# A change to a kernel

A Trainium2 kernel in Tile. Each change is traced through the code before it is run; then its result is given, and at the end why.

## The inputs

From the reference program:

~~~python
D_MODEL = 1024
BATCH = 1
SEQ = 512
DEPTH = 1
CHUNK = 64
MIX_WIDTH = D_MODEL
CONV_W = MIX_WIDTH // 2
LRU_W = MIX_WIDTH - CONV_W
N_CONV_HEADS = 8
N_LRU_HEADS = 8
CONV_HD = CONV_W // N_CONV_HEADS
LRU_HD = LRU_W // N_LRU_HEADS
SHORT_CONV_K = 3
LRU_CONV_K = 4
LRU_C = 8.0
N_IN = 3 * CONV_W + 2 * LRU_W
PEER_HEADS = 8
PEER_TOPK = 16
N_KEYS = 128
N_EXPERTS = N_KEYS * N_KEYS
PEER_DK = 128
PEER_DK_HALF = PEER_DK // 2
PEER_BLOCK = 128
EPS = 1e-6
Q_BLOCK = 128
A_HEADS = 8
A_HEAD_DIM = 64
A_WIDTH = A_HEADS * A_HEAD_DIM
B_HEADS = 8
B_Q_RANK = 256
B_KV_RANK = 128
B_NOPE = 64
B_ROPE = 32
B_V_DIM = 64
B_WIDTH = B_HEADS * B_V_DIM
ROPE_BASE = 10000.0
FFN_HIDDEN = 2816
NORM_EPS = 1e-6
NEG_INF = -1e30
IN_SIZES = (A_WIDTH, A_WIDTH, A_WIDTH, A_HEADS, B_Q_RANK, B_KV_RANK, B_ROPE, D_MODEL, D_MODEL)
IN_WIDTH = 3 * A_WIDTH + A_HEADS + B_Q_RANK + B_KV_RANK + B_ROPE + 2 * D_MODEL
_drawn_inputs = setup_inputs
def setup_inputs(seed=0):
    out = dict(first_inputs(seed))
    for name, value in second_inputs(seed + 1).items():
        if name != "x":
            out[name + "_2"] = value
    return out
def setup_inputs(seed=0):
    import zlib
    import numpy as np
    out = dict(_drawn_inputs(seed))
    spreads = {}
    factors = {'norm1_g': 4.772,
     'conv_b_b': 2.77,
     'b_r': 8.0,
     'b_i': 8.0,
     'gn_a': 8.0,
     'gn_b': 8.0,
     'norm2_g': 6.252,
     'norm_mix_g_2': 3.368,
     'q_a_norm_g_2': 8.0,
     'kv_a_norm_g_2': 8.0,
     'b_gate_2': 8.0,
     'norm_ffn_g_2': 6.956}
    for name, (base, spread) in spreads.items():
        noise = np.random.default_rng([zlib.crc32(name.encode()), seed]).standard_normal(out[name].shape)
        drawn = base * np.exp(spread * noise) if base else spread * noise
        out[name] = __import__('jax').numpy.asarray(drawn.astype(out[name].dtype))
    for name, factor in factors.items():
        out[name] = (out[name] * factor).astype(out[name].dtype)
    return out
~~~

## The kernel

This version passes the check below. Parts that the changes do not touch are left out, as marked.

~~~python
from contextlib import ExitStack
import numpy as np
import concourse.bass as bass
import concourse.tile as tile
from concourse import mybir
F32 = mybir.dt.float32
F32R = mybir.dt.float32r
F16 = mybir.dt.float16
I32 = mybir.dt.int32
U32 = mybir.dt.uint32
AF = mybir.ActivationFunctionType
ALU = mybir.AluOpType
AX = mybir.AxisListType
PSUM = bass.MemoryType.PSUM
DRAM = bass.MemoryType.DRAM
P = 128
T = 512
D = 1024
KT = D // P
TD = 384
RING = 22
SP = 66
U_EVERY = 3.5
G_EVERY = 4
W_ACT = 1.0
W_BOTH = 4.3
W_V = 1.9
LAST = 3
NE = 128
TB = 16
NTB = TD // TB
W_IN = (0, 1, 4, 5, 2, 3, 6, 7, 8, 9)
HEADS = {7: (0, 4, 5, 6, 7), 16: (1, 2), 19: (3,)}
GATE_A = (1, 4, 5, 7)
GATE_B = (1, 3, 5, 6)
EPS = 1e-6
NEG = -3.0e38
FF = 2816
FT = FF // P
ROWS = [16 // (a + 1) for a in range(16)]
STARTS = [sum(ROWS[:a]) for a in range(16)]
NCAND = sum(ROWS)
VECS = [("c", 8), ("b_ada", 48), ("norm1", 8), ("norm2", 8), ("final", 8), ("tap_a", 12), ("tap_b", 16),
# ... lines 44 to 46 left out
VOFF = {}
# ... lines 48 to 51 left out
NV = _o
class K:
    def __init__(self, tc, a, ctx):
        self.tc, self.nc, self.a, self.ctx = tc, tc.nc, a, ctx
    def pool(self, name, bufs=1, space=None, ctx=None, side=None):
        kw = {} if space is None else {"space": space}
        if side:
            kw["side"] = side
        if space is not DRAM:
            kw["reuse_waits"] = "tile"
        return (ctx or self.ctx).enter_context(self.tc.tile_pool(name=name, bufs=bufs, **kw))
    def v(self, name, i=0, n=1):
        o, w = VOFF[name]
        return self.vec[:, o + i:o + i + n]
    def after(self, ins, before):
        self.tc.add_manual_dep(ins.ins, before.ins.name, mybir.DependencyInfo(
            mybir.DependencyClass.NoSync, mybir.DependencyReason.SCHED_ONLY), reason="pace")
    def split(self, hi, lo, src, eng=None):
        self.nc.scalar.activation(hi, src, AF.Copy)
        (eng or self.nc.vector).tensor_tensor(lo, src, hi.bitcast(F32), op=ALU.subtract)
    def wload(self, src, cols):
        raw = self.rawp.tile([P, 2048], F32, name="raw")
        self.nc.sync.dma_start(raw[:, :cols], src)
        return raw
    def wsplit(self, raw, pool=None, name=None, bufs=2, eng=None):
        cols = raw.shape[1]
        if pool is None:
            hi = self.whp.tile([P, 1024], F32R, name="whi")
            lo = self.wlp.tile([P, 1024], F32R, name="wlo")
        else:
            hi, lo = [pool.tile([P, cols], F32R, name=name + x, bufs=bufs) for x in "hl"]
        self.split(hi[:, :cols], lo[:, :cols], raw, eng)
        return hi, lo
    def mm3(self, out, trip, start=True, stop=True):
        nc = self.nc
        n = len(trip)
        first = None
        for i, (wh, wl, xh, xl) in enumerate(trip):
            ins = nc.tensor.matmul(out, wh, xh, start=start and i == 0, stop=False)
            first = first or ins
            nc.tensor.matmul(out, wh, xl, start=False, stop=False)
            nc.tensor.matmul(out, wl, xh, start=False, stop=stop and i == n - 1)
        return first
    def proj(self, blocks, kt, xh, xl, fn, psp, nb=256, m=P, tag="mm", ntok=T, behind=(), pre=None, eng=None, order=None):
        n = 0
        xh, xl = [x if isinstance(x, list) else [x[:, k] for k in range(kt)] for x in (xh, xl)]
        for i, src in enumerate(blocks):
            raw = pre if i == 0 and pre is not None else self.wload(src, kt * nb)
            g = max(1, 1024 // nb)
            ws = []
            for k0 in range(0, kt, g):
                kn = min(g, kt - k0)
                h, l = self.wsplit(raw[:, k0 * nb:(k0 + kn) * nb], eng=eng)
                ws += [(h[:, i * nb:(i + 1) * nb], l[:, i * nb:(i + 1) * nb]) for i in range(kn)]
            for j in range(nb // m):
                ps = psp(n) if callable(psp) else psp.tile([P, T], F32, name="mm", tag=tag)
                s = slice(j * m, (j + 1) * m)
                first = self.mm3(ps[:m, :ntok], [(ws[k][0][:, s], ws[k][1][:, s], xh[k][:, :ntok], xl[k][:, :ntok])
                                                 for k in order or range(kt)])
                if n < len(behind):
                    self.after(first, behind[n])
                fn(n, ps)
                n += 1
    def stat(self, st, sq, first, last, tts=range(T // P)):
        nc = self.nc
        for tt in tts:
            ins = nc.tensor.matmul(st[:, tt:tt + 1], sq[:, tt * P:(tt + 1) * P], self.ones[:, :1],
                             start=first and tt == 0, stop=last and tt == tts[-1], skip_group_check=True)
        return ins
    def sumsq(self, st, n, src, acc, sq, eng=None):
        nc = self.nc
        sq = acc if n == 0 else sq
        nc.scalar.activation(sq, src, AF.Square)
        if 0 < n < KT - 1:
            (eng or nc.vector).tensor_tensor(acc, acc, sq, op=ALU.add)
        if n >= KT - 2:
            self.stat(st, acc if n < KT - 1 else sq, n == KT - 2, n == KT - 1)
    def rstd(self, out, st, n):
        nc = self.nc
        nc.vector.tensor_scalar(out, st, 1.0 / n, EPS, op0=ALU.mult, op1=ALU.add)
        nc.vector.reciprocal(out, out)
        nc.scalar.activation(out, out, AF.Sqrt)
    def bcast(self, out, tok, tts=range(T // P)):
        for tt in tts:
            ins = self.nc.tensor.transpose(out[:, tt * P:(tt + 1) * P], tok[:, tt:tt + 1].to_broadcast([P, P]),
                                           self.ident)
        return ins
    def build(self):
        nc, tc, a = self.nc, self.tc, self.a
        cp = self.pool("const")
        self.rawp = self.pool("raw", 3)
# ... lines 143 to 145 left out
        self.vec = cp.tile([P, NV], F32, name="vec")
        nc.sync.dma_start(self.vec, a["vec"])
        self.ones = cp.tile([P, P], F32, name="ones")
        nc.vector.memset(self.ones, 1.0)
        jp = cp.tile([P, P], I32, name="jp")
        nc.gpsimd.iota(jp, pattern=[[1, P]], base=0, channel_multiplier=-1)
        self.ident = cp.tile([P, P], F32, name="ident")
        nc.vector.tensor_scalar(self.ident, jp, 0.0, None, op0=ALU.is_equal)
        self.ada = cp.tile([P, 6, KT], F32, name="ada")
        self.A1 = cp.tile([P, KT], F32, name="A1")
        self.A2 = cp.tile([P, KT], F32, name="A2")
        dp = self.pool("x1d", 1, DRAM)
        self.x1d = dp.tile([P, KT, T], F32, name="x1d")
        self.csd = dp.tile([P, T], F32, name="csd")
        self.resd = dp.tile([P, KT, T], F32, name="resd")
        self.hh = hp.tile([P, KT, T], F32R, name="hh")
        self.hl = hp.tile([P, KT, T], F32R, name="hl")
        self.rt = cp.tile([P, 3, 4], F32, name="rt")
        self.fm = cp.tile([P, KT], F32, name="fm")
        nc.vector.tensor_tensor(self.fm, self.v("final", 0, 8), self.v("nmix", 0, 8), op=ALU.mult)
        self.h2g = cp.tile([P, D], F32, name="h2g")
        self.first()
        self.peer()
        self.second()
    def log1p(self, out, e, s, s2, acc):
        nc = self.nc
        nc.vector.tensor_scalar(acc, e, 2.0, None, op0=ALU.add)
        nc.vector.reciprocal(acc, acc)
        nc.vector.tensor_tensor(s, e, acc, op=ALU.mult)
        nc.vector.tensor_tensor(s2, s, s, op=ALU.mult)
        nc.vector.tensor_scalar(acc, s2, 2.0 / 17, 2.0 / 15, op0=ALU.mult, op1=ALU.add)
        for n in (13, 11, 9, 7, 5, 3, 1):
            nc.vector.tensor_tensor(acc, acc, s2, op=ALU.mult)
            nc.vector.tensor_scalar(acc, acc, 2.0 / n, None, op0=ALU.add)
        nc.vector.tensor_tensor(out, acc, s, op=ALU.mult)
    def first(self):
        nc, tc, a = self.nc, self.tc, self.a
        with ExitStack() as ctx:
            sp = self.pool("f1", 1, ctx=ctx)
            wk = self.pool("f2", 2, ctx=ctx)
            xres = self.pool("x0", 1, None, ctx, "right").tile([P, KT, T], F32, name="xres")
            psp = self.pool("fps", 3, PSUM, ctx)
            pst = self.pool("fst", 1, PSUM, ctx)
            psr = self.pool("fpr", 2, PSUM, ctx)
            hh, hl = self.hh, self.hl
            y = sp.tile([P, 8, T], F32, name="y")
            rg = sp.tile([P, 4, T], F32, name="rg")
            ig = sp.tile([P, 4, T], F32, name="ig")
            th = sp.tile([P, 4, T], F32, name="th")
            def ada_part(part, bufs=None):
                acc = wk.tile([P, D], F32, name="acc", bufs=1) if part else \
                    rg[:, :2].rearrange("p a t -> p (a t)")
                for q in range(4):
                    if bufs is None:
                        raw = (th, rg, ig)[(4 * part + q) % 3]
                    else:
                        raw = bufs[q] if q < len(bufs) else self.rawp.tile([P, 4, T], F32, name="raw")
                    raw = raw.rearrange("p a t -> p (a t)")
                    (nc.gpsimd if bufs is None else nc.sync).dma_start(
                        raw.rearrange("p (k n) -> p k n", k=2), a["w_ada"][part, :, 2 * q:2 * q + 2])
                    for k in range(2):
                        s = raw[:, k * D:(k + 1) * D]
                        sc = cact[:, 2 * q + k:2 * q + k + 1]
                        if bufs is None:
                            nc.scalar.activation(s if q or k else acc, s, AF.Copy, scale=sc)
                            if q or k:
                                nc.gpsimd.tensor_tensor(acc, acc, s, op=ALU.add)
                        elif q or k:
                            self.row = nc.vector.scalar_tensor_tensor(acc, s, sc, acc, op0=ALU.mult, op1=ALU.add)
                        else:
                            nc.vector.tensor_scalar(acc, s, sc, None, op0=ALU.mult)
                return lambda *order: ada_sum(part, acc, *order)
            def ada_sum(part, acc, order=None):
                ps = pst.tile([P, KT], F32, name="adp")
                for j0, j1 in ((0, 2), (2, KT)) if part == 0 else ((0, KT),):
                    for j in range(j0, j1):
                        ins = nc.tensor.matmul(ps[:, j:j + 1], acc[:, j * P:(j + 1) * P], self.ones[:, :1],
                                               start=True, stop=True)
                        if order and j == 0:
                            self.after(ins, order)
                    ins = nc.vector.tensor_tensor(self.ada[:, part, j0:j1], ps[:, j0:j1],
                                                  self.v("b_ada", part * 8 + j0, j1 - j0), op=ALU.add)
                    self.row = self.row if j0 else ins
            cact = sp.tile([P, KT], F32, name="cact")
            nc.scalar.activation(cact, self.v("c", 0, 8), AF.Silu)
            for k in range(0, KT, 4):
                nc.sync.dma_start(xres[:, k:k + 4], a["xT"][:, k:k + 4])
            ada_part(1, [y[:, :4], y[:, 4:], rg, ig])()
            nc.vector.scalar_tensor_tensor(self.A1, self.ada[:, 1], 1.0, self.v("norm1", 0, 8),
                                           op0=ALU.add, op1=ALU.mult)
            st = pst.tile([P, 4], F32, name="st")
            sacc = sp.tile([P, T], F32, name="sacc")
            for k in range(KT):
                self.sumsq(st, k, xres[:, k], sacc, wk.tile([P, T], F32, name="sq"), nc.gpsimd)
            rt = sp.tile([P, 4], F32, name="rt")
            self.rstd(rt, st, D)
            R1 = psr.tile([P, T], F32, name="R", tag="R")
# ... lines 243 to 256 left out
            pre = self.rawp.tile([P, 2048], F32, name="raw")
            first = nc.sync.dma_start(pre, a["w_in"][W_IN[0]])
            nl = sp.tile([P, 8, 4], F32, name="nl")
# ... lines 260 to 270 left out
            wrh = sp.tile([P, 8 * P], F32R, name="wrh")
            wrl = sp.tile([P, 8 * P], F32R, name="wrl")
            self.split(wrh, wrl, wri, nc.gpsimd)
            sel = sp.tile([P, 2], F32, name="sel")
# ... lines 275 to 278 left out
            def conv(out, xp, taps, n, bias=None):
                if bias is None:
                    nc.vector.tensor_scalar(out, xp[:, n - 1:n - 1 + T], taps[:, n - 1:n], None, op0=ALU.mult)
                else:
                    nc.vector.tensor_scalar(out, xp[:, n - 1:n - 1 + T], taps[:, n - 1:n], bias,
                                            op0=ALU.mult, op1=ALU.add)
                for k in range(n - 1):
                    nc.vector.scalar_tensor_tensor(out, xp[:, k:k + T], taps[:, k:k + 1], out,
                                                   op0=ALU.mult, op1=ALU.add)
            def zfn(n, ps):
                if n < 4:
                    xp = wk.tile([P, T + 3], F32, name="xp")
                    nc.vector.memset(xp[:, :3], 0.0)
                    nc.scalar.activation(xp[:, 3:], ps, AF.Copy)
                    xh = wk.tile([P, T], F32, name="xh")
                    conv(xh, xp, self.v("tap_b", 4 * n, 4), 4, self.v("conv_b", n))
                    xhh = wk.tile([P, T], F32R, name="xhh")
                    xhl = wk.tile([P, T], F32R, name="xhl")
                    self.split(xhh, xhl, xh)
                    for g, (dst, b) in enumerate(((rg, "b_r"), (ig, "b_i"))):
                        pr = psr.tile([P, T], F32, name="pr", tag="R")
                        w = slice((g * 4 + n) * P, (g * 4 + n + 1) * P)
                        self.mm3(pr, [(wrh[:, w], wrl[:, w], xhh, xhl)])
                        nc.scalar.activation(dst[:, n], pr, AF.Sigmoid, bias=self.v(b, n))
                    nc.vector.tensor_tensor(ig[:, n], ig[:, n], xh, op=ALU.mult)
                    if n == 3:
                        lru()
                elif n < 8:
                    ge = wk.tile([P, T], F32, name="ge")
                    nc.scalar.activation(ge, ps, AF.Gelu_apprx_tanh)
                    nc.vector.tensor_tensor(y[:, n], y[:, n], ge, op=ALU.mult)
                    if n in HEADS:
                        head_stats(HEADS[n])
                else:
                    c, w = divmod(n - 8, 3)
                    if w == 0:
                        gcs[c] = wk.tile([P, T], F32, name="gc")
                        nc.scalar.activation(gcs[c], ps, AF.Copy)
                    elif w == 1:
                        xp = wk.tile([P, T + 3], F32, name="xp")
                        nc.vector.memset(xp[:, :2], 0.0)
                        nc.vector.tensor_tensor(xp[:, 2:2 + T], gcs[c], ps, op=ALU.mult)
                        cv = wk.tile([P, T], F32, name="cv")
                        conv(cv, xp, self.v("tap_a", 3 * c, 3), 3)
                        gcs[c] = cv
                    else:
                        nc.vector.tensor_tensor(y[:, c], gcs[c], ps, op=ALU.mult)
                        if n in HEADS:
                            head_stats(HEADS[n])
            def lru():
# ... lines 329 to 332 left out
                for c in range(4):
                    a2 = wk.tile([P, T], F32, name="a2")
# ... lines 335 to 341 left out
            def head_stats(cs):
                n = len(cs)
                hs = pst.tile([P, n, 4, 2], F32, name="hs", tag="hs", bufs=1)
                for i, c in enumerate(cs):
                    sq = wk.tile([P, T], F32, name="sq")
                    nc.scalar.activation(sq, y[:, c], AF.Square)
                    for tt in range(4):
                        nc.tensor.matmul(hs[:, i, tt], sq[:, tt * P:(tt + 1) * P], sel, start=True, stop=True)
                r = wk.tile([P, n, 4, 2], F32, name="hr")
                self.rstd(r, hs, 64)
                for i, c in enumerate(cs):
                    rr = wk.tile([P, 4, 2, 64], F32, name="hrr")
                    nc.scalar.activation(rr, r[:, i, :, :, None].to_broadcast([P, 4, 2, 64]), AF.Copy)
                    R = psr.tile([P, T], F32, name="R", tag="R")
                    for tt in range(4):
                        nc.tensor.transpose(R[:, tt * P:(tt + 1) * P], rr[:, tt].rearrange("p h d -> p (h d)"),
                                            self.ident)
                    g = self.v("gn_a", c) if c < 4 else self.v("gn_b", c - 4)
                    nc.vector.scalar_tensor_tensor(y[:, c], y[:, c], g, R, op0=ALU.mult, op1=ALU.mult)
            for i in W_IN:
                self.proj([a["w_in"][i]], KT, hh, hl, lambda n, ps: zfn(2 * i + n, ps), psp,
                          pre=pre if i == W_IN[0] else None,
                          eng=nc.gpsimd if i in W_IN[:2] else None)
                if i == 1:
                    for part in (2, 4, 3):
                        ada_part(part)()
                    part5 = ada_part(5)
            nc.vector.scalar_tensor_tensor(self.A2, self.ada[:, 4], 1.0, self.v("norm2", 0, 8),
                                           op0=ALU.add, op1=ALU.mult)
            for c in range(KT):
                self.split(hh[:, c], hl[:, c], y[:, c])
            st2 = pst.tile([P, 4], F32, name="st2", tag="st")
            def ofn(n, ps):
                nc.vector.scalar_tensor_tensor(xres[:, n], ps, self.ada[:, 2, n:n + 1], xres[:, n],
                                               op0=ALU.mult, op1=ALU.add)
                self.sumsq(st2, n, xres[:, n], sacc, wk.tile([P, T], F32, name="sq"))
            self.proj([a["w_out"][i] for i in range(4)], KT, hh, hl, ofn, psp,
                      order=(4, 5, 6, 7, 0, 1, 2, 3))
            nc.sync.dma_start(self.x1d, xres)
            rt2 = sp.tile([P, 4], F32, name="rt2")
            self.rstd(rt2, st2, D)
            R2 = psr.tile([P, T], F32, name="R", tag="R")
            part5(self.bcast(R2, rt2))
            hg = th[:, :2].rearrange("p a (b t) -> p (a b) t", t=P)
            for k in range(KT):
                t = wk.tile([P, T], F32, name="t")
                nc.vector.scalar_tensor_tensor(t, xres[:, k], self.A2[:, k:k + 1], R2, op0=ALU.mult, op1=ALU.mult)
                b = self.ada[:, 3, k:k + 1]
                nc.scalar.activation(hh[:, k], t, AF.Identity, bias=b)
                nc.vector.scalar_tensor_tensor(hl[:, k], t, b, hh[:, k].bitcast(F32), op0=ALU.add, op1=ALU.subtract)
                if TD < T:
                    nc.vector.tensor_scalar(hg[:, k], t[:, TD:], b, None, op0=ALU.add)
                    if k % 4 == 3:
                        tp = psr.tile([P, T], F32, name="tp", tag="R")
                        for j in range(4):
                            nc.tensor.transpose(tp[:, j * P:(j + 1) * P], hg[:, k - 3 + j], self.ident)
                        nc.scalar.activation(self.h2g[:, (k - 3) * P:(k + 1) * P], tp, AF.Copy)
    def topk(self, tile_i, sc, tkp, consts, res):
        nc = self.nc
        stc, wtc, btc = consts
        s1 = tkp.tile([P, 16, 16], F32, name="s1")
        ix = tkp.tile([P, 16, 16], U32, name="ix")
# ... lines 404 to 418 left out
        cand = tkp.tile([P, 8, NCAND], F32, name="cand")
# ... lines 420 to 427 left out
        bv = tkp.tile([P, 8, 16], F32, name="bv")
        bp = tkp.tile([P, 8, 16], U32, name="bp")
# ... lines 430 to 441 left out
        e = tkp.tile([P, 16, 8], F32, name="e")
# ... lines 443 to 445 left out
        sm = tkp.tile([P, 8], F32, name="sm")
# ... lines 447 to 450 left out
        pos = tkp.tile([P, 16, 8], F16, name="pos")
        nc.vector.tensor_copy(pos, bp.rearrange("p h k -> p k h"))
        ij = tkp.tile([P, 2, 16, 8], F16, name="ij")
        nc.vector.tensor_copy(ij, ix.rearrange("p (h c) r -> p c r h", c=2))
        di = tkp.tile([P, 16, 8], F16, name="di")
# ... lines 456 to 459 left out
        ge = tkp.tile([P, 16, P], F16, name="ge")
        nc.vector.tensor_tensor(ge, pf[:, None, :].to_broadcast([P, 16, P]), stc, op=ALU.is_ge)
        m = tkp.tile([P, 16, P], F16, name="m")
        def tree(out):
            for n in (8, 4, 2):
                nc.vector.tensor_tensor(m[:, :n], m[:, :n], m[:, n:2 * n], op=ALU.add)
            nc.vector.tensor_tensor(out, m[:, 0], m[:, 1], op=ALU.add)
        def by_head(x):
            return x[:, :, None, :].to_broadcast([P, 16, 16, 8])
# ... lines 469 to 474 left out
        bb = tkp.tile([P, P], F16, name="bb")
# ... lines 476 to 483 left out
    def peer(self):
        nc, tc, a = self.nc, self.tc, self.a
        hh, hl = self.hh, self.hl
        NT = TD // P
        with ExitStack() as ctx:
            gd = self.pool("gdram", 1, DRAM, ctx)
            gdram = gd.tile([NTB, P, P, TB], F32, name="gdram")
# ... lines 491 to 496 left out
            def u_step(e, eng=None):
# ... lines 498 to 501 left out
                ps = pact.tile([P, TD], F32, name="act")
                self.mm3(ps, [(hi[:, k], lo[:, k], hh[:, k, :TD], hl[:, k, :TD]) for k in range(KT)])
                if e < SP:
                    r = pers.tile([P, TD], F32, name="sp", bufs=2)
                    nc.scalar.activation(r, ps, AF.Gelu)
                    nc.sync.dma_start(actd[e], r)
                else:
                    r = rp.tile([P, TD], F32, name="ring", bufs=RING)
                    nc.scalar.activation(r, ps, AF.Gelu)
                    ring[e] = r
            def act(e):
                if e >= SP:
                    return ring.pop(e)
                r = pers.tile([P, TD], F32, name="sp", bufs=2)
                nc.sync.dma_start(r, actd[e])
                return r
            gres = {n: pers.tile([P, P], F32, name="gr" + n) for n in "ijg"}
            gidx = pers.tile([P, P], I32, name="gidx")
            dots = pers.tile([P, P], F32, name="dots")
            grp = self.pool("grow", 3, ctx=ctx)
            coef = [None]
            acc = [None]
            def behind(ins):
                if coef[0] is not None:
                    self.after(ins, coef[0])
            def gather(n, k):
                row = grp.tile([P, D], F32, name="row")
                nc.gpsimd.indirect_dma_start(out=row, out_offset=None, in_=a[n],
                                             in_offset=bass.IndirectOffsetOnAxis(ap=gidx[:, k:k + 1], axis=0))
                return row
# ... lines 532 to 548 left out
            actd = gd.tile([max(SP, 1), P, TD], F32, name="actd")
            scd = gd.tile([T // P, P, 16 * P], F32, name="scd")
            with ExitStack() as pctx:
# ... lines 552 to 554 left out
                kh = kp.tile([P, 8, 256], F32R, name="kh")
                kl = kp.tile([P, 8, 256], F32R, name="kl")
                raw = self.wload(a["keys"], 2048)
                self.split(kh.rearrange("p a b -> p (a b)"), kl.rearrange("p a b -> p (a b)"), raw)
                qh = kp.tile([P, 8, T], F32R, name="qh")
                ql = kp.tile([P, 8, T], F32R, name="ql")
                def qfn(n, ps):
                    self.split(qh[:, n], ql[:, n], ps)
                self.proj([a["w_q"][i] for i in range(4)], KT, hh, hl, qfn, pps, tag="pps")
                tr = stp.tile([P, 4, T], F32, name="tr", tag="scst")
# ... lines 565 to 567 left out
                hpi = kp.tile([P, 1], F32, name="hpi")
# ... lines 569 to 571 left out
                for tt in reversed(range(T // P)):
                    s = slice(tt * P, (tt + 1) * P)
                    sc = stp.tile([P, 16 * P], F32, name="scst")
                    for hp in range(4):
                        ps = pps.tile([P, T], F32, name="scp", tag="pps")
# ... lines 577 to 582 left out
            with ExitStack() as pctx:
# ... lines 584 to 589 left out
                stc = kp.tile([P, 16, P], F16, name="stc")
                wtc = kp.tile([P, 16, P], F16, name="wtc")
                btc = kp.tile([P, 16, P], F16, name="btc")
# ... lines 593 to 596 left out
                io32 = kp.tile([P, P], I32, name="io32")
                nc.gpsimd.iota(io32, pattern=[[1, P]], base=0, channel_multiplier=0)
                iota4 = kp.tile([P, P, 4], F16, name="iota4")
                nc.vector.tensor_copy(iota4, io32[:, :, None].to_broadcast([P, P, 4]))
                def scores(tt):
                    sc = scp.tile([P, 16, P], F32, name="sc")
                    nc.sync.dma_start(sc.rearrange("p a b -> p (a b)"), scd[tt])
                    return sc
                def gates(tt, res):
                    pt = pps.tile([P, 3, P], F32, name="pt", tag="pps")
                    for n, x in enumerate("ijg"):
                        nc.tensor.transpose(pt[:, n], res[x], self.ident)
                    it = tkp.tile([P, 2, P], F16, name="it", bufs=2)
                    nc.vector.tensor_copy(it, pt[:, :2])
                    gs = tkp.tile([P, P], F32, name="gs", bufs=2)
                    nc.vector.tensor_scalar(gs, pt[:, 2], 2048.0, None, op0=ALU.mult)
                    gt = tkp.tile([P, 2, P], F16, name="gt", bufs=2)
# ... lines 614 to 616 left out
                    for b in range(P // TB):
                        stage = ohp.tile([P, P, TB], F32, name="stage")
                        for half in range(2):
                            t0 = b * TB + half * 8
                            def bc(x):
                                return x[:, t0:t0 + 8].rearrange("p (g t) -> p g t", t=4)[:, :, None, :] \
                                    .to_broadcast([P, 2, P, 4])
                            io = iota4[:, None].to_broadcast([P, 2, P, 4])
                            oj, oi, oa = [ohp.tile([P, 2, P, 4], F16, name=x) for x in ("oj", "oi", "oa")]
# ... lines 626 to 629 left out
                            for q in range(2):
                                ps = pgs.tile([P, 4, P], F32, name="pg")
# ... lines 632 to 639 left out
                def chain():
# ... lines 641 to 643 left out
                    for n, tt in enumerate(order):
                        res = gres if tt == NT else {n: tkp.tile([P, P], F32, name="tr" + n, bufs=2) for n in "ijg"}
# ... lines 646 to 650 left out
                        else:
                            gf = tkp.tile([P, P], F32, name="gf")
# ... lines 653 to 674 left out
            outs = [[pout.tile([P, 512], F32, name=f"po{tt}{d}") for tt in range(NT)] for d in range(2)]
            vraw = {}
            G = {}
            late = []
            def v_step(e):
# ... lines 680 to 682 left out
                if e % 8 == 0:
                    G[0] = vp.tile([P, NTB, 8, TB], F32, name="G")
                    nc.sync.dma_start(G[0], gdram[:, :, e:e + 8, :].rearrange("b j i t -> j b i t"))
                c = vp.tile([P, TD], F32, name="cf")
# ... lines 687 to 689 left out
                ch = vp.tile([P, TD], F32R, name="ch", bufs=LAST)
                cl = vp.tile([P, TD], F32R, name="cl", bufs=LAST)
                self.split(ch, cl, c)
                vh, vl = self.wsplit(vraw[0][:, z:z + D])
                def half(d):
                    w = slice(d * 512, (d + 1) * 512)
                    for tt in range(NT):
                        s = slice(tt * P, (tt + 1) * P)
                        self.mm3(outs[d][tt], [(ch[:, s], cl[:, s], vh[:, w], vl[:, w])],
                                 start=e == 0, stop=e == NE - 1)
# ... lines 700 to 704 left out
            acc[0] = epi.tile([P, D], F32, name="acc")
# ... lines 706 to 721 left out
            def evac(d):
                ot.clear()
                for tt in range(NT):
                    o = epi.tile([P, 512], F32, name="ot", bufs=2 * NT)
                    self.evac = nc.scalar.activation(o, outs[d][tt], AF.Copy)
                    ot.append(o)
                if TD < T:
                    ot.append(acc[0][:, d * 512:(d + 1) * 512])
            def turn(k):
                x1 = x2[k] = epi.tile([P, T], F32, name="x1", bufs=6)
                nc.sync.dma_start(x1, self.x1d[:, k])
                tp = pact.tile([P, T], F32, name="tpo", tag="act")
# ... lines 734 to 757 left out
        rest = two_pi
# ... lines 759 to 776 left out
    def attend(self, q, k, v, nq, scale, bias, out, row, pools):
        nc = self.nc
        wk, pss, pst, psv, unit = pools
        ph, pl = unit("ph").bitcast(F32R), unit("pl").bitcast(F32R)
        for qt in range(nq):
            n = (qt + 1) * P
            s = slice(qt * P, n)
            S = pss.tile([P, T], F32, name="S")
# ... lines 785 to 787 left out
            lg = wk.tile([P, T], F32, name="lg", bufs=5)
            sm = wk.tile([P, 4], F32, name="sm", bufs=5)
# ... lines 790 to 796 left out
            pt = pst.tile([P, 4, P], F32, name="pt", tag="pt")
# ... lines 798 to 800 left out
        o = psv.tile([P, T], F32, name="o", tag="o")
# ... lines 802 to 808 left out
    def second(self):
        nc, tc, a = self.nc, self.tc, self.a
        hh, hl, x2 = self.hh, self.hl, self.x2
        NQ = T // P
        dr = self.pool("sdram", 1, DRAM)
        n8d = dr.tile([8, T], F32, name="n8d")
        gated = dr.tile([16, P, T], F32, name="gated")
        up = self.pool("sU", 1, None, None, "right")
        with ExitStack() as octx:
# ... lines 818 to 825 left out
            def unit(tag):
                return up.tile([P, 4, T], F32, name="u" + tag, tag=tag)
            def bank(n):
                pool, tag = ((pss, "S"), (psm, "mm"), (pss, "S"), (psg, "g"), (pst, "pt"), (pst, "pt"))[n % 6]
                return pool.tile([P, T], F32, name="mm", tag=tag)
            cs = op.tile([P, T], F32, name="cs")
            nc.sync.dma_start(cs, self.csd)
            E = op.tile([P, 96], F32, name="E")
            nc.vector.tensor_copy(E, self.ident[:, :96])
            nc.vector.tensor_copy(E[96:, 64:96], self.ident[96:, 96:])
            mA = op.tile([P, T], F32, name="mA")
            mB = op.tile([P, T], F32, name="mB")
# ... lines 838 to 853 left out
            st = psx.tile([P, 2, NQ], F32, name="st", tag="x")
# ... lines 855 to 864 left out
            Rr = op.tile([P, T], F32, name="Rr")
            Rp = psx.tile([P, T], F32, name="Rp", tag="x")
# ... lines 867 to 870 left out
            cqn = [op.tile([P, 2, T], F32R, name=f"cqn{i}") for i in range(2)]
            ckn = [op.tile([P, T], F32R, name=f"ckn{i}") for i in range(2)]
            ks = [[op.tile([P, T], F32R, name=f"k{i}{n}") for i in range(2)] for n in range(2)]
            c8, n8 = ub[:8, 2], ub[:8, 3]
            cT = op.tile([P, NQ, 8], F32, name="cT")
            yf = op.tile([P, 4, T], F32, name="yf")
            def rope(t, ps):
                nc.vector.tensor_tensor(t, cs, ps, op=ALU.mult)
                o = psx.tile([P, T], F32, name="ro", tag="x")
                nc.tensor.matmul(o[:96], E, t, start=True, stop=True)
                return o
            cqs = []
            def norm(tiles, g, n, dst):
                st = psv.tile([P, 4], F32, name="stn", tag="o")
# ... lines 885 to 888 left out
                r = wk.tile([P, 4], F32, name="nr")
                self.rstd(r, st, n)
                R = psv.tile([P, T], F32, name="Rn", tag="o")
# ... lines 892 to 896 left out
            def forget(sp):
                z = ua[:8, 3]
                nc.vector.tensor_scalar(z, sp[:8], self.v("b_forget")[:8], None, op0=ALU.add)
                p = psx.tile([P, NQ, 8], F32, name="zT", tag="x")
# ... lines 901 to 908 left out
                p = psx.tile([P, T], F32, name="lf", tag="x")
# ... lines 910 to 915 left out
                p = psx.tile([P, NQ, 8], F32, name="cTp", tag="x")
# ... lines 917 to 939 left out
            def gate_tiles():
                def fn(n, ps):
                    t = wk.tile([P, T], F32, name="gt", tag="t3", bufs=3)
                    nc.vector.tensor_tensor(t, Rr, ps, op=ALU.mult)
                    nc.sync.dma_start(gated[gi[0]], t)
                    gi[0] += 1
                for i in range(8):
                    self.proj([a["w_in2"][8 + i]], KT, hh, hl, fn, psg, tag="g", behind=self.anchor)
                    yield
# ... lines 949 to 959 left out
            def qk(dst, scale):
                def fn(n, ps):
                    t = wk.tile([P, T], F32, name="qt", tag="t3", bufs=3)
                    nc.vector.scalar_tensor_tensor(t, ps, scale, Rr, op0=ALU.mult, op1=ALU.mult)
                    self.split(dst[n][0], dst[n][1], t)
                return fn
            def va_proj(blk):
# ... lines 967 to 971 left out
                for tt in range(NQ):
# ... lines 973 to 975 left out
                    t = wk.tile([P, 256], F32, name="vt", tag="t3", bufs=3)
                    nc.vector.tensor_scalar(t, ps[:, :256], rt[:, 2, tt:tt + 1], None, op0=ALU.mult)
                    self.split(va[blk][0][:, tt], va[blk][1][:, tt], t)
            for half in range(2):
# ... lines 980 to 986 left out
                for h in range(4 * half, 4 * half + 4):
                    pr, row = h // 2, 64 * (h % 2)
                    pq = pr - 2 * half
                    if h == 0:
                        nb = psx.tile([P, T], F32, name="nb", tag="x")
                        nc.tensor.matmul(nb, self.ident[:8, h:h + 1].to_broadcast([8, P]), n8, start=True, stop=True)
                    else:
                        nb = wk.tile([P, T], F32, name="nb")
                        nc.sync.dma_start(nb, n8d[h:h + 1].to_broadcast([P, T]))
                    def bias(qt, b):
                        n = (qt + 1) * P
                        nc.vector.scalar_tensor_tensor(b[:, :n], nb[:, :n], cT[:, qt, h:h + 1], mA[:, T - n:],
                                                       op0=ALU.add, op1=ALU.add)
                        return b[:, :n]
# ... lines 1001 to 1019 left out
            for tt in range(NQ):
                s = slice(tt * P, (tt + 1) * P)
                ps = psm.tile([P, T], F32, name="mm")
                self.mm3(ps, [(ckn[0][:, s], ckn[1][:, s], h[:, :512], l[:, :512])])
                self.split(vb[0][:, tt], vb[1][:, tt], ps)
            for hd in range(8):
# ... lines 1026 to 1028 left out
                ps = psm.tile([P, T], F32, name="mm")
# ... lines 1030 to 1036 left out
                ps = psm.tile([P, T], F32, name="mm")
# ... lines 1038 to 1078 left out
        Rp = psv.tile([P, T], F32, name="xR", tag="o")
        self.bcast(Rp, self.rt[:, 0])
        nc.scalar.activation(Rx, Rp, AF.Copy)
        st = psx.tile([P, 4], F32, name="fst", tag="x")
        def ofn(n, ps):
            r = ur[:, n % 2]
            nc.sync.dma_start(r, self.resd[:, n])
            nc.vector.scalar_tensor_tensor(r, r, self.v("final", n), Rx, op0=ALU.mult, op1=ALU.mult)
            nc.vector.tensor_tensor(hm[n], r, ps, op=ALU.add)
            self.sumsq(st, n, hm[n], us[:, 2], us[:, n % 2])
            g = self.v("nffn", n)
            nc.scalar.activation(hh[:, n], hm[n], AF.Copy, scale=g)
            nc.vector.scalar_tensor_tensor(hl[:, n], hm[n], g, hh[:, n].bitcast(F32),
                                           op0=ALU.mult, op1=ALU.subtract)
# ... lines 1093 to 1095 left out
        rt = tp.tile([P, 4], F32, name="frt")
        self.rstd(rt, st, D)
        Rp = psv.tile([P, T], F32, name="fR", tag="o")
        self.bcast(Rp, rt)
        Rf = tp.tile([P, T], F32, name="Rf")
        nc.scalar.activation(Rf, Rp, AF.Copy)
        slots = [u[:, i].bitcast(F32R) for u in [unit(x) for x in ("ph", "pl", "0", "1", "2", "3")] for i in range(4)]
        slots += [tp.tile([P, T], F32R, name=f"ah{i}") for i in range(2 * FT - len(slots))]
        ah = [slots[::2], slots[1::2]]
        sil = [None, None]
        def gfn(n, ps):
            t = wk.tile([P, T], F32, name="ft", bufs=3)
            nc.vector.tensor_tensor(t, Rf, ps, op=ALU.mult)
            if n % 2 == 0:
                sil[1] = nc.scalar.activation(t, t, AF.Silu)
                sil[0] = t
            else:
                nc.vector.tensor_tensor(t, t, sil[0], op=ALU.mult)
                self.split(ah[0][n // 2], ah[1][n // 2], t)
        self.proj([a["w_gu"][i] for i in range(FT)], KT, hh, hl, gfn, bank)
        st3 = psx.tile([P, 4], F32, name="ost", tag="x")
        sacc = tp.tile([P, T], F32, name="sacc")
        rt3 = tp.tile([P, 4], F32, name="ort")
        wd = [tp.tile([P, 3 * P], F32R, name=f"wd{i}") for i in range(2)]
        self.after(nc.scalar.activation(rt3, self.ones[:, :4], AF.Sqrt), sil[1])
        def down(ps, w, half, k0, k1, s):
            h, l = w
            return self.mm3(ps[:, s], [(h[:, (k - k0) * P:(k - k0 + 1) * P], l[:, (k - k0) * P:(k - k0 + 1) * P],
                                 ah[0][half * 11 + k][:, s], ah[1][half * 11 + k][:, s]) for k in range(k0, k1)],
                     start=half == 0 and k0 == 0, stop=half == 1 and k0 == 8)
        def groups(n, own=None):
            for half in range(2):
                raw = self.wload(a["w_dn"][n, half], 1408)
                for k0, k1 in ((0, 8), (8, 11)):
                    w = own if own and half and k0 else None
                    if w:
                        self.split(w[0], w[1], raw[:, k0 * P:k1 * P])
                    yield w or self.wsplit(raw[:, k0 * P:k1 * P]), half, k0, k1
        for n in range(KT - 1):
# ... lines 1135 to 1138 left out
            self.sumsq(st3, n, hm[n], sacc, wk.tile([P, T], F32, name="sq"))
        n = KT - 1
        sq = wk.tile([P, T], F32, name="sq")
        hs = [slice(0, T // 2), slice(T // 2, T)]
        pss2 = [bank(n + i) for i in range(2)]
        def finish(i):
            s, tts = hs[i], range(2 * i, 2 * i + 2)
            nc.vector.tensor_tensor(hm[n][:, s], hm[n][:, s], pss2[i][:, s], op=ALU.add)
            nc.scalar.activation(sq[:, s], hm[n][:, s], AF.Square)
            marks.append(self.stat(st3, sq, False, True, tts))
            self.rstd(rt3[:, 2 * i:2 * i + 2], st3[:, 2 * i:2 * i + 2], D)
            R3 = psv.tile([P, T], F32, name="oR", tag="o")
            marks.append(self.bcast(R3, rt3, tts))
            return R3
        def scale(i, R3):
            s = hs[i]
            for k in range(KT):
                nc.vector.scalar_tensor_tensor(hm[k][:, s], hm[k][:, s], self.v("nfin", k), R3[:, s],
                                               op0=ALU.mult, op1=ALU.mult)
                if k % 2:
                    nc.sync.dma_start(a["out"][k - 1:k + 1, :, s].rearrange("k p t -> p k t"),
                                      uv[k // 4][:, k % 4 - 1:k % 4 + 1, s])
        gs = list(groups(n, wd))
        marks = []
        for i in range(2):
# ... lines 1164 to 1167 left out
            scale(i, finish(i))
def _blocks(w, nb):
    k, n = w.shape
    return np.ascontiguousarray(w.reshape(k // P, P, n // nb, nb).transpose(2, 1, 0, 3)).reshape(n // nb, P, -1)
def _cols(v):
    return np.asarray(v).reshape(-1, P).T
INV_FREQ = [1.0, 0.5623413324356079, 0.3162277638912201, 0.17782793939113617, 0.10000000149011612,
# ... lines 1175 to 1177 left out
def layout(i):
# ... lines 1179 to 1183 left out
    def put(name, m):
        c, w = VOFF[name]
        vec[:m.shape[0], c:c + w] = m
# ... lines 1187 to 1206 left out
    put("invf", np.tile(np.asarray(INV_FREQ, f), 8)[:, None])
# ... lines 1208 to 1251 left out
def kernel(**inputs):
# ... lines 1253 to 1256 left out
    aps = {n: nc.dram_tensor(f"in_{n}_dram", x.shape, mybir.dt.from_np(x.dtype), kind="ExternalInput").ap()
           for n, x in arrays.items()}
    aps["out"] = nc.dram_tensor("out_0_dram", (KT, P, T), F32, kind="ExternalOutput").ap()
# ... lines 1260 to 1266 left out
~~~

## The check

Each version is built for the chip and then run in the instruction-level simulator with its race detector on. The run must end, and the outputs must be finite and agree with the reference within bounds. A version can fail by a data race, a semaphore race, a deadlock, NaN or inf, wrong values, a read of memory that it has not written, or a refusal by the build. The simulator fills memory that was never written with NaN and refuses most reads of bytes that still belong to an earlier tile. Tile gives a tile its slot at its first write; tiles of one tag take their slots in the order in which the code first writes them, while other ready work may be reordered; a deadlock over slots is found when the kernel is built.

## Change 1, to the kernel above

~~~diff
--- before.py
+++ after.py
@@ -33,6 +33,7 @@
 HEADS = {7: (0, 4, 5, 6, 7), 16: (1, 2), 19: (3,)}
 GATE_A = (1, 4, 5, 7)
 GATE_B = (1, 3, 5, 6)
+ADA_IN = {2: (2, 2), 3: (2, 2), 6: (2, 1), 7: (2, 1), 8: (2, 0)}
 EPS = 1e-6
 NEG = -3.0e38
 FF = 2816
@@ -92,8 +93,9 @@
             nc.tensor.matmul(out, wh, xl, start=False, stop=False)
             nc.tensor.matmul(out, wl, xh, start=False, stop=stop and i == n - 1)
         return first
-    def proj(self, blocks, kt, xh, xl, fn, psp, nb=256, m=P, tag="mm", ntok=T, behind=(), pre=None, eng=None, order=None):
+    def proj(self, blocks, kt, xh, xl, fn, psp, nb=256, m=P, tag="mm", ntok=T, behind=(), pre=None, eng=None, order=None, last=0):
         n = 0
+        order = order or range(kt)
         xh, xl = [x if isinstance(x, list) else [x[:, k] for k in range(kt)] for x in (xh, xl)]
         for i, src in enumerate(blocks):
             raw = pre if i == 0 and pre is not None else self.wload(src, kt * nb)
@@ -103,14 +105,24 @@
                 kn = min(g, kt - k0)
                 h, l = self.wsplit(raw[:, k0 * nb:(k0 + kn) * nb], eng=eng)
                 ws += [(h[:, i * nb:(i + 1) * nb], l[:, i * nb:(i + 1) * nb]) for i in range(kn)]
+            pss = [None] * (nb // m)
+            n0 = n
+            def part(j, ks):
+                s = slice(j * m, (j + 1) * m)
+                if ks[0] == order[0]:
+                    pss[j] = psp(n0 + j) if callable(psp) else psp.tile([P, T], F32, name="mm", tag=tag)
+                first = self.mm3(pss[j][:m, :ntok],
+                                 [(ws[k][0][:, s], ws[k][1][:, s], xh[k][:, :ntok], xl[k][:, :ntok]) for k in ks],
+                                 start=ks[0] == order[0], stop=ks[-1] == order[-1])
+                if ks[0] == order[0] and n0 + j < len(behind):
+                    self.after(first, behind[n0 + j])
+            cut = kt - last if last and i == 0 else 0
+            if cut:
+                for j in range(nb // m):
+                    part(j, order[:cut])
             for j in range(nb // m):
-                ps = psp(n) if callable(psp) else psp.tile([P, T], F32, name="mm", tag=tag)
-                s = slice(j * m, (j + 1) * m)
-                first = self.mm3(ps[:m, :ntok], [(ws[k][0][:, s], ws[k][1][:, s], xh[k][:, :ntok], xl[k][:, :ntok])
-                                                 for k in order or range(kt)])
-                if n < len(behind):
-                    self.after(first, behind[n])
-                fn(n, ps)
+                part(j, order[cut:])
+                fn(n, pss[j])
                 n += 1
     def stat(self, st, sq, first, last, tts=range(T // P)):
         nc = self.nc
@@ -192,37 +204,38 @@
             rg = sp.tile([P, 4, T], F32, name="rg")
             ig = sp.tile([P, 4, T], F32, name="ig")
             th = sp.tile([P, 4, T], F32, name="th")
-            def ada_part(part, bufs=None):
+            def ada_row(acc, s, k):
+                sc = cact[:, k:k + 1]
+                if k:
+                    self.row = nc.vector.scalar_tensor_tensor(acc, s, sc, acc, op0=ALU.mult, op1=ALU.add)
+                else:
+                    nc.vector.tensor_scalar(acc, s, sc, None, op0=ALU.mult)
+            def ada_part(part, bufs):
                 acc = wk.tile([P, D], F32, name="acc", bufs=1) if part else \
                     rg[:, :2].rearrange("p a t -> p (a t)")
                 for q in range(4):
-                    if bufs is None:
-                        raw = (th, rg, ig)[(4 * part + q) % 3]
-                    else:
-                        raw = bufs[q] if q < len(bufs) else self.rawp.tile([P, 4, T], F32, name="raw")
+                    raw = bufs[q] if q < len(bufs) else self.rawp.tile([P, 4, T], F32, name="raw")
                     raw = raw.rearrange("p a t -> p (a t)")
-                    (nc.gpsimd if bufs is None else nc.sync).dma_start(
-                        raw.rearrange("p (k n) -> p k n", k=2), a["w_ada"][part, :, 2 * q:2 * q + 2])
+                    nc.sync.dma_start(raw.rearrange("p (k n) -> p k n", k=2), a["w_ada"][part, :, 2 * q:2 * q + 2])
                     for k in range(2):
-                        s = raw[:, k * D:(k + 1) * D]
-                        sc = cact[:, 2 * q + k:2 * q + k + 1]
-                        if bufs is None:
-                            nc.scalar.activation(s if q or k else acc, s, AF.Copy, scale=sc)
-                            if q or k:
-                                nc.gpsimd.tensor_tensor(acc, acc, s, op=ALU.add)
-                        elif q or k:
-                            self.row = nc.vector.scalar_tensor_tensor(acc, s, sc, acc, op0=ALU.mult, op1=ALU.add)
-                        else:
-                            nc.vector.tensor_scalar(acc, s, sc, None, op0=ALU.mult)
-                return lambda *order: ada_sum(part, acc, *order)
-            def ada_sum(part, acc, order=None):
+                        ada_row(acc, raw[:, k * D:(k + 1) * D], 2 * q + k)
+                return lambda: ada_sum(part, acc)
+            def ada_rest():
+                bufs = [x[:, 2 * i:2 * i + 2].rearrange("p a t -> p (a t)") for x in (th, rg) for i in range(2)]
+                for n, part in enumerate((2, 4, 3, 5)):
+                    i = 2 * (n % 2)
+                    acc = ig[:, i:i + 2].rearrange("p a t -> p (a t)")
+                    for k in range(KT):
+                        nc.gpsimd.dma_start(bufs[k % 4], a["w_ada"][part, :, k])
+                        ada_row(acc, bufs[k % 4], k)
+                        yield
+                    ada_sum(part, acc)
+            def ada_sum(part, acc):
                 ps = pst.tile([P, KT], F32, name="adp")
                 for j0, j1 in ((0, 2), (2, KT)) if part == 0 else ((0, KT),):
                     for j in range(j0, j1):
-                        ins = nc.tensor.matmul(ps[:, j:j + 1], acc[:, j * P:(j + 1) * P], self.ones[:, :1],
-                                               start=True, stop=True)
-                        if order and j == 0:
-                            self.after(ins, order)
+                        nc.tensor.matmul(ps[:, j:j + 1], acc[:, j * P:(j + 1) * P], self.ones[:, :1],
+                                         start=True, stop=True)
                     ins = nc.vector.tensor_tensor(self.ada[:, part, j0:j1], ps[:, j0:j1],
                                                   self.v("b_ada", part * 8 + j0, j1 - j0), op=ALU.add)
                     self.row = self.row if j0 else ins
@@ -358,14 +371,16 @@
                                             self.ident)
                     g = self.v("gn_a", c) if c < 4 else self.v("gn_b", c - 4)
                     nc.vector.scalar_tensor_tensor(y[:, c], y[:, c], g, R, op0=ALU.mult, op1=ALU.mult)
+            rest = ada_rest()
+            def ada_steps(n):
+                for _ in range(n):
+                    next(rest, None)
             for i in W_IN:
-                self.proj([a["w_in"][i]], KT, hh, hl, lambda n, ps: zfn(2 * i + n, ps), psp,
-                          pre=pre if i == W_IN[0] else None,
+                def fn(n, ps):
+                    zfn(2 * i + n, ps)
+                    ada_steps(ADA_IN.get(i, (0, 0))[n])
+                self.proj([a["w_in"][i]], KT, hh, hl, fn, psp, pre=pre if i == W_IN[0] else None,
                           eng=nc.gpsimd if i in W_IN[:2] else None)
-                if i == 1:
-                    for part in (2, 4, 3):
-                        ada_part(part)()
-                    part5 = ada_part(5)
             nc.vector.scalar_tensor_tensor(self.A2, self.ada[:, 4], 1.0, self.v("norm2", 0, 8),
                                            op0=ALU.add, op1=ALU.mult)
             for c in range(KT):
@@ -375,13 +390,14 @@
                 nc.vector.scalar_tensor_tensor(xres[:, n], ps, self.ada[:, 2, n:n + 1], xres[:, n],
                                                op0=ALU.mult, op1=ALU.add)
                 self.sumsq(st2, n, xres[:, n], sacc, wk.tile([P, T], F32, name="sq"))
+                ada_steps(2)
             self.proj([a["w_out"][i] for i in range(4)], KT, hh, hl, ofn, psp,
-                      order=(4, 5, 6, 7, 0, 1, 2, 3))
+                      order=(4, 5, 6, 7, 0, 1, 2, 3), last=1)
             nc.sync.dma_start(self.x1d, xres)
             rt2 = sp.tile([P, 4], F32, name="rt2")
             self.rstd(rt2, st2, D)
             R2 = psr.tile([P, T], F32, name="R", tag="R")
-            part5(self.bcast(R2, rt2))
+            self.bcast(R2, rt2)
             hg = th[:, :2].rearrange("p a (b t) -> p (a b) t", t=P)
             for k in range(KT):
                 t = wk.tile([P, T], F32, name="t")
~~~

### Trace

1. The diff, in order.
 - `ADA_IN`: a step table keyed by `w_in` block.
 - `proj`: takes `last`, normalises `order`, and moves the matmuls into `part(j, ks)`. The PSUM tiles sit in `pss`, and `cut` applies to block 0 only.
 - `ada_row`, `ada_part`, `ada_rest`: the Scalar/GpSimd row path goes. A generator loads 1024-column rows into halves of `th` and `rg`, and accumulates in halves of `ig`.
 - `ada_sum`: drops `order`. It uses PSUM tag `adp` and writes `self.ada[:, part]`.
 - The `W_IN` loop: a named `fn` calls `zfn` and then `ada_steps`. The block computing parts 2, 4, 3 and 5 after `i == 1` is removed.
 - `ofn`: adds `ada_steps(2)`. The output `proj` gets `last=1`.
 - `part5(self.bcast(R2, rt2))` becomes `self.bcast(R2, rt2)`.

2. `proj` without `last`. `cut` is 0, so `order[0:]` is the whole order. `start=ks[0] == order[0]` and `stop=ks[-1] == order[-1]` are both true, as in the old single `mm3`. A range slices to a range and compares by element, so callers without `order` give the same matmuls. `psp(n0 + j)` gives the old numbers, because n rises by one per j. The closure uses `ws`, `pss` and `n0` within the same trip only. Nothing changes there.

3. `proj` with `last=1`, block 0, kt = 8. `cut` = 7.
 - j = 0: `order[:7]` = (4,5,6,7,0,1,2). `start` holds at 4, and `stop` is 2 == 3, false.
 - j = 1: the same, in a second tile.
 - Then `part(0, (3,))`: start is 3 == 4, false, and stop is true. `fn(0, pss[0])` follows, then j = 1 likewise.

 Do two open groups clear each other's bits? The Trainium skill's page on PSUM says that a `first_mm` clears the bank holding the output, on the quadrants written. Each `[P, T]` F32 tile is 2048 bytes, one bank, and pool `fps` has 3 slots, so the groups sit in different banks. The second group's start cannot reach the first.

4. Do all of `ws` stay live over both passes? With nb = 256, g = 4, there are two `whi` and two `wlo` tiles per block. The old j = 1 loop also read both after j = 0, so the number held at once has not grown. `xh[3]` is split from `y[:, 3]` before the proj is written, and only the k order matters. No fault here.

5. Operands of the new rows. `bufs` are `th[:, 0:2]`, `th[:, 2:4]`, `rg[:, 0:2]` and `rg[:, 2:4]`, each 2 x 512 = 1024 F32 columns per partition. `a["w_ada"][part, :, k]` is one k of the former `2 * q:2 * q + 2` slice viewed as `(k n)` with k = 2, hence 1024 columns. The accumulator `ig[:, i:i + 2]` is 1024 columns too. `cact[:, k:k + 1]` is a `[P, 1]` scalar in SBUF, written by the Silu activation. VectorE takes tensors and a pointer scalar at quadrant 0. These are legal.

6. Could the generator trample live `rg`, `ig` or `th`? `zfn` writes `rg[:, n]` and `ig[:, n]` for n = 0 to 3, in blocks 0 and 1, and `lru()` is called at n == 3. The first nonzero `ADA_IN` entry in `W_IN` order is block 2, after blocks 0, 1, 4 and 5. Parts of `lru` are left out, but it is issued before the generator's writes, and Tile orders these by tile accesses. `hg` reuses `th[:, :2]` after the last `ofn`, in code order, so the same tracking covers it.

7. PSUM tag `adp` keeps its shape `[P, KT]`. `ada_sum` for parts 2, 4 and 3 takes its one branch `((0, KT),)`, eight one-column matmuls with start and stop. They share a bank, and each start clears bits only; nothing accumulates later. The add into `self.ada` reads the stored data. This is sound when it is called.

8. When is it called? The body is `for k in range(KT): ... yield`, and then `ada_sum(part, acc)`. The sum therefore runs only on the resume after the eighth yield. Counting the `next` calls in the `W_IN` loop:
 - i = 0, 1, 4, 5: none.
 - i = 2: 2 + 2, total 4.
 - i = 3: 2 + 2, total 8. These are rows 0 to 7 of part 2.
 - i = 6: 2 + 1. The ninth call first runs `ada_sum(2)`, then row 0 of part 4. Total 11.
 - i = 7: 2 + 1, total 14.
 - i = 8: 2 + 0, total 16. The sixteenth call does row 7 of part 4 and stops at the yield.
 - i = 9: `.get(i, (0, 0))`, none.

 At the loop's end `ada_sum(2)` has been issued, and `ada_sum(4)` has not.

9. The next printed line after the loop, with nothing left out between, is `nc.vector.scalar_tensor_tensor(self.A2, self.ada[:, 4], 1.0, self.v("norm2", 0, 8), ...)`. Who writes `self.ada[:, 4]` before it? The writer is `self.ada[:, part, j0:j1]` in `ada_sum`. The removed block `for part in (2, 4, 3): ada_part(part)()` used to issue that for part 4; now it is issued by call 17, in `ofn` n = 0. `rest` is a new name in `first`, so no unchanged left-out line can advance it. Lines 243 to 256 are left out; the surviving `ada_part` requires `bufs`, and the generator is the printed source of part 4.

 Could Tile delay the read until the later write? It tracks accesses in traced order, so a read traced before the write becomes a write-after-read edge. The read goes first on every schedule. `ada` is a `const` tile with bufs 1, already holding part 1, so its slot exists, but columns 32 to 39 have no writer. The read returns memory never written, which the simulator fills with NaN. A2 then spoils `t`, `hh` and `hl`.

10. The remaining count. `ofn` runs 8 times with 2 steps, calls 17 to 32. Call 17 runs `ada_sum(4)` and row 0 of part 3; call 25 runs `ada_sum(3)` and row 0 of part 5; call 32 does row 7 of part 5. `ada_sum(5)` would need call 33, which nothing makes, while the old `part5(...)` call is gone. So `self.ada[:, 5]` is never written either; its reader is not printed, `turn` being partly left out. `self.ada[:, 2]` is in place before `ofn`, and `self.ada[:, 3]` before the final loop.

11. Weighing. The split accumulation, the buffers and the operands hold. The generator is off by one resume at two places. The earlier is the A2 line reading `self.ada[:, 4]` before any write, certain on every schedule. The missing part 5 follows later. The forecast is a read of memory never written; its visible symptom would be NaN in A2, so the NaN class is the nearest alternative.

Verdict before the run: it reads memory that it has not written, or goes out of bounds (chance of passing: 3 in 100).

### Result

The version read memory that it had not written, or went out of bounds.

~~~text
RuntimeError: Attempt to read data for sbuf tensor ada_78 (id: 10) accessed memory that's uninitialized
~~~

## Trying a fix

Steps 8 to 10 found this: `ada_78` is the tile `self.ada`, and the A2 line reads part 4 after 16 `next` calls while `ada_sum` waits for call 17. Summing before the eighth yield repairs part 4, and part 5 at call 32, with `ADA_IN` unchanged.

~~~diff
--- before.py
+++ after.py
@@ -229,6 +229,7 @@
                         nc.gpsimd.dma_start(bufs[k % 4], a["w_ada"][part, :, k])
                         ada_row(acc, bufs[k % 4], k)
+                        if k == KT - 1:
+                            ada_sum(part, acc)
                         yield
-                    ada_sum(part, acc)
             def ada_sum(part, acc):
                 ps = pst.tile([P, KT], F32, name="adp")
~~~

The sums now fall at calls 8, 16, 24 and 32: parts 2 and 4 before the A2 line, parts 3 and 5 within `ofn`, before their readers. The same eight rows feed each sum, and tag `adp` keeps its slot. The remaining risk is a second fault hidden behind the NaN read, for instance in a left-out user of `th`, `rg` or `ig`, or in the split accumulation; the printed code shows none. Chance of passing: 91 in 100.

The patched version passed the check.

The run confirms that the early reads are gone and all values agree; the patched version was not run on a chip. The patch cures the fault and keeps every row step of the change. One extra `next` before the A2 line would also serve: it would be call 17 and issue `ada_sum(4)`, and the last call in `ofn` would then be call 33 and issue `ada_sum(5)`. "before their readers" rests, for part 5, on left-out lines; the message names only the tile, and the A2 line is the only printed line that reads a part of it not yet written.

## Why change 1 failed

Code after a generator's last `yield` runs only on one resume more than there are yields, and Tile takes dependencies in the order traced, so a later write cannot feed an earlier read. Before the change, `ada_part(part)()` in the loop and `part5(...)` after it issued the sums outright.

A chip would be harmed too (not run): by the code, A2 would be computed from whatever the SBUF held.

The trace in hindsight. The forecast was right. Steps 8 and 9 decided it, and the recount agrees with their totals. Only the symptom in steps 9 and 11, a NaN that reaches A2, did not come, because the simulator refused the read itself. Step 10's second fault, the missing sum of part 5, follows from the code and was probably not reached by the run, which stopped at its first such read; the patched version does not have it. Step 6 rested partly on the left-out `lru` lines. If the A2 line is the reader, the result shows that Tile did not hold that read back for the later write. That the patched version differs only in the place of the `ada_sum` call supports steps 2 to 7, in the simulator only.

To carry over. When straight-line work becomes a generator advanced by counted `next` calls, count the resumes against each result's first reader, and remember that code after the last `yield` needs one resume more than there are yields.
